# A change to a kernel

A Trainium2 kernel in Tile. Each change is traced through the code before it is run; then its result is given, and at the end why.

## The inputs

From the reference program:

~~~python
D_MODEL = 1024
BATCH = 1
SEQ = 1024
DEPTH = 2
N_MIXERS = 2
N_MLA_LAYERS = (DEPTH + 1) // 2
N_DIFF_LAYERS = DEPTH // 2
MLA_NOPE = 128
MLA_ROPE = 64
MLA_V = 128
MLA_HEADS = D_MODEL // MLA_V
MLA_Q_LORA = 384
MLA_KV_LORA = 256
MLA_ROPE_THETA = 10000.0
DIFF_HEAD_DIM = 64
DIFF_HEADS = D_MODEL // (2 * DIFF_HEAD_DIM)
DIFF_ROT_DIM = DIFF_HEAD_DIM // 4
ROPE_THETA = 500000.0
D_FF = 4 * D_MODEL
Q_BLOCK = 128
DEEPNORM_ALPHA = (2 * DEPTH) ** 0.25
DEEPNORM_BETA = (8 * DEPTH) ** -0.25
LN_EPS = 1e-5
RMS_EPS = 1e-6
kernel_name = "hybrid_mla_diffattn_deepnorm"
_drawn_inputs = setup_inputs
def setup_inputs(seed: int = 0) -> dict:
    key = jax.random.key(seed)
    ks = jax.random.split(key, 24)
    f32 = jnp.float32
    nrm = lambda k, shape, scale: jax.random.normal(k, shape, f32) * scale
    na, nd, L = N_MLA_LAYERS, N_DIFF_LAYERS, DEPTH
    x = jax.random.normal(ks[0], (BATCH, SEQ, D_MODEL), f32)
    offsets = jax.random.randint(ks[1], (BATCH, 1), 0, 4096, dtype=jnp.int32)
    positions = (jnp.arange(SEQ, dtype=jnp.int32)[None, :] + offsets).astype(jnp.int32)
    return {
        "x": x,
        "positions": positions,
        "ln_mix_g": 1.0 + nrm(ks[2], (L, D_MODEL), 0.02),
        "ln_mix_b": nrm(ks[3], (L, D_MODEL), 0.02),
        "mla_w_dq": nrm(ks[4], (na, D_MODEL, MLA_Q_LORA), D_MODEL ** -0.5),
        "mla_q_norm": 1.0 + nrm(ks[5], (na, MLA_Q_LORA), 0.02),
        "mla_w_uq": nrm(ks[6], (na, MLA_Q_LORA, MLA_HEADS * (MLA_NOPE + MLA_ROPE)), MLA_Q_LORA ** -0.5),
        "mla_w_dkv": nrm(ks[7], (na, D_MODEL, MLA_KV_LORA + MLA_ROPE), D_MODEL ** -0.5),
        "mla_kv_norm": 1.0 + nrm(ks[8], (na, MLA_KV_LORA), 0.02),
        "mla_w_ukv": nrm(ks[9], (na, MLA_KV_LORA, MLA_HEADS * (MLA_NOPE + MLA_V)), MLA_KV_LORA ** -0.5),
        "mla_w_o": nrm(ks[10], (na, MLA_HEADS * MLA_V, D_MODEL), DEEPNORM_BETA * (MLA_HEADS * MLA_V) ** -0.5),
        "diff_w_qkv": nrm(ks[11], (nd, D_MODEL, 3 * DIFF_HEADS * 2 * DIFF_HEAD_DIM), D_MODEL ** -0.5),
        "diff_lambda_q1": nrm(ks[12], (nd, DIFF_HEAD_DIM), 0.1),
        "diff_lambda_k1": nrm(ks[13], (nd, DIFF_HEAD_DIM), 0.1),
        "diff_lambda_q2": nrm(ks[14], (nd, DIFF_HEAD_DIM), 0.1),
        "diff_lambda_k2": nrm(ks[15], (nd, DIFF_HEAD_DIM), 0.1),
        "diff_subln": 1.0 + nrm(ks[16], (nd, 2 * DIFF_HEAD_DIM), 0.02),
        "diff_w_o": nrm(ks[17], (nd, DIFF_HEADS * 2 * DIFF_HEAD_DIM, D_MODEL), DEEPNORM_BETA * D_MODEL ** -0.5),
        "ln_ffn_g": 1.0 + nrm(ks[18], (L, D_MODEL), 0.02),
        "ln_ffn_b": nrm(ks[19], (L, D_MODEL), 0.02),
        "ffn_w_up": nrm(ks[20], (L, D_MODEL, D_FF), D_MODEL ** -0.5),
        "ffn_w_down": nrm(ks[21], (L, D_FF, D_MODEL), DEEPNORM_BETA * D_FF ** -0.5),
    }
def setup_inputs(seed=0):
    import zlib
    import numpy as np
    out = dict(_drawn_inputs(seed))
    spreads = {}
    factors = {'mla_q_norm': 8.0,
     'mla_kv_norm': 8.0,
     'diff_lambda_q1': 3.893,
     'diff_lambda_q2': 8.0,
     'diff_lambda_k2': 3.407,
     'diff_subln': 65.557}
    for name, (base, spread) in spreads.items():
        noise = np.random.default_rng([zlib.crc32(name.encode()), seed]).standard_normal(out[name].shape)
        drawn = base * np.exp(spread * noise) if base else spread * noise
        out[name] = __import__('jax').numpy.asarray(drawn.astype(out[name].dtype))
    for name, factor in factors.items():
        out[name] = (out[name] * factor).astype(out[name].dtype)
    return out
~~~

## The kernel

This version passes the check below.

~~~python
import math
from contextlib import ExitStack
import numpy as np
import concourse.bass as bass
import concourse.tile as tile
from concourse import mybir
from concourse.masks import make_identity
from concourse._compat import with_exitstack
F32 = mybir.dt.float32
F32R = mybir.dt.float32r
BF16 = mybir.dt.bfloat16
I32 = mybir.dt.int32
AF = mybir.ActivationFunctionType
ALU = mybir.AluOpType
AX = mybir.AxisListType
DRAM = bass.MemoryType.DRAM
PSUM = bass.MemoryType.PSUM
P = 128
S = 1024
D = 1024
NT = S // P
KT = D // P
H = 8
DFF = 4096
NF = DFF // P
QL = 384
KVL = 256
RP = 64
MLA_SCALE = (128 + 64) ** -0.5
DIFF_SCALE = 64 ** -0.5
ALPHA = 4 ** 0.25
LAMBDA_INIT = 0.8 - 0.6 * math.exp(-0.3)
LN_EPS = 1e-5
RMS_EPS = 1e-6
NEG = -1e30
MAGIC = 12582912.0
TWO_PI_PARTS = []
_rest = 2 * math.pi
for _ in range(3):
    _e = math.floor(math.log2(_rest)) - 7
    _c = math.floor(_rest / 2.0 ** _e) * 2.0 ** _e
    TWO_PI_PARTS.append(_c)
    _rest -= _c
TWO_PI_PARTS.append(float(np.float32(_rest)))
PI_IN = 3.1415925
def inv_freq_table():
    cols = []
    for d, theta in ((64, 10000.0), (16, 500000.0)):
        e = -(np.arange(0, d, 2, dtype=np.float32) / np.float32(d))
        cols.append((np.float64(theta) ** e.astype(np.float64)).astype(np.float32))
    return np.concatenate(cols)[None, :]
@with_exitstack
def trunk(ctx: ExitStack, tc: tile.TileContext, a: dict, inv_freq: bass.AP, out: bass.AP):
    nc = tc.nc
    ctx.enter_context(nc.allow_non_contiguous_dma(reason="weight column blocks"))
    def pool(name, bufs=1, **kw):
        return tc.tile_pool(name=name, bufs=bufs, **kw)
    def phase_pool(stack, name, bufs=1, side="left"):
        return stack.enter_context(pool(name, bufs, side=side, reuse_waits="tile"))
    cp = ctx.enter_context(pool("const"))
    xtp = ctx.enter_context(pool("xt", 8))
    wp = ctx.enter_context(pool("w"))
    sm = ctx.enter_context(pool("small", 4))
    dram = ctx.enter_context(pool("dram", 1, space=DRAM))
    ps = ctx.enter_context(pool("ps", 2, space=PSUM))
    def ps_wide(name):
        return ps.tile([P, 1024], F32, tag="s", name=name)
    def ps_tp(name):
        return ps.tile([P, 512], F32, tag="tp", name=name)
    def ps_mm(name):
        return ps.tile([P, 512], F32, tag="mm", name=name)
    def f(t):
        return t.bitcast(F32)
    ident = cp.tile([P, P], F32, name="ident")
    make_identity(nc, ident)
    ident_r = cp.tile([P, P], F32R, name="ident_r")
    nc.vector.tensor_copy(out=ident_r, in_=ident)
    ident_b = cp.tile([P, P], BF16, name="ident_b")
    nc.vector.tensor_copy(out=ident_b, in_=ident)
    mask_b = cp.tile([P, P], BF16, name="mask_b")
    nc.gpsimd.memset(mask_b, 0.0)
    nc.gpsimd.affine_select(
        out=mask_b, in_=mask_b, pattern=[[-1, P]], compare_op=ALU.is_ge, fill=NEG, base=0, channel_multiplier=1
    )
    ones_r = cp.tile([P, P], F32R, name="ones_r")
    nc.vector.memset(f(ones_r), 1.0)
    def consts(name, values):
        t = cp.tile([P, len(values)], F32, name=name)
        for n, v in enumerate(values):
            nc.vector.memset(t[:, n : n + 1], v)
        return t
    eps_t = consts("eps_t", [LN_EPS, RMS_EPS])
    def bcast(src, n, name, p_, tag):
        t = p_.tile([P, n], F32, name=name, tag=tag)
        nc.gpsimd.dma_start(out=t, in_=src.to_broadcast([P, n]))
        return t
    NFR = 40
    trig_s = cp.tile([P, NT, NFR], F32, name="trig_s")
    trig_c = cp.tile([P, NT, NFR], F32, name="trig_c")
    with pool("trig") as tg:
        pos_i = tg.tile([P, NT], I32, name="pos_i")
        nc.sync.dma_start(out=pos_i, in_=a["positions"].rearrange("o (i p) -> p (o i)", p=P))
        frq = bcast(inv_freq, NFR, "frq", tg, "frq")
        pos_f = tg.tile([P, NT], F32, name="pos_f")
        nc.vector.tensor_copy(out=pos_f, in_=pos_i)
        ang = tg.tile([P, NT, NFR], F32, name="ang")
        nc.vector.tensor_tensor(
            out=ang,
            in0=pos_f.unsqueeze(2).to_broadcast([P, NT, NFR]),
            in1=frq.unsqueeze(1).to_broadcast([P, NT, NFR]),
            op=ALU.mult,
        )
        for shift, dst, nm in ((0.0, trig_s, "s"), (0.25, trig_c, "c")):
            n = tg.tile([P, NT, NFR], F32, name=f"n_{nm}")
            nc.vector.tensor_scalar(
                out=n, in0=ang, scalar1=1.0 / (2 * math.pi), scalar2=shift, op0=ALU.mult, op1=ALU.add
            )
            nc.vector.tensor_scalar(out=n, in0=n, scalar1=MAGIC, scalar2=None, op0=ALU.add)
            nc.vector.tensor_scalar(out=n, in0=n, scalar1=-MAGIC, scalar2=None, op0=ALU.add)
            r = tg.tile([P, NT, NFR], F32, name=f"r_{nm}")
            src = ang
            for c in TWO_PI_PARTS:
                nc.vector.scalar_tensor_tensor(out=r, in0=n, scalar=-c, in1=src, op0=ALU.mult, op1=ALU.add)
                src = r
            if shift:
                nc.vector.tensor_scalar(out=r, in0=r, scalar1=math.pi / 2, scalar2=None, op0=ALU.add)
            nc.vector.tensor_scalar(out=r, in0=r, scalar1=PI_IN, scalar2=-PI_IN, op0=ALU.min, op1=ALU.max)
            sin_ins = nc.scalar.activation(dst, r, AF.Sin)
    with tc.issue_after(sin_ins.ins):
        nc.scalar.preload_act_table_set("natural_log_exp_and_others")
    def split(hi, lo, src, scale=None):
        nc.scalar.copy(out=hi, in_=src)
        nc.vector.tensor_tensor(out=lo, in0=src, in1=f(hi), op=ALU.subtract)
    def rstd_of(ms, col, name):
        y = sm.tile([P, 1], F32, tag="rs_y", name=f"y_{name}")
        r = sm.tile([P, 1], F32, tag="rs_r", name=f"r_{name}")
        t = sm.tile([P, 1], F32, tag="rs_t", name=f"t_{name}")
        nc.vector.tensor_tensor(out=y, in0=ms, in1=eps_t[:, col : col + 1], op=ALU.add)
        nc.scalar.activation(t, y, AF.Ln)
        nc.scalar.activation(r, t, AF.Exp, scale=-0.5)
        nc.vector.tensor_tensor(out=t, in0=r, in1=r, op=ALU.mult)
        nc.vector.scalar_tensor_tensor(out=t, in0=t, scalar=-0.5, in1=y, op0=ALU.mult, op1=ALU.mult)
        nc.vector.scalar_tensor_tensor(out=r, in0=t, scalar=1.5, in1=r, op0=ALU.add, op1=ALU.mult)
        return r
    def load_split(src, dims, name, hi=None, lo=None, p_=None, tag="ws", bufs=6):
        raw = wp.tile([P] + dims, F32, tag="raw", name=f"{name}_raw", bufs=3)
        if isinstance(src, list):
            for n, part in enumerate(src):
                nc.sync.dma_start(out=raw[:, n], in_=part)
        else:
            nc.sync.dma_start(out=raw, in_=src)
        if hi is None:
            hi = p_.tile([P] + dims, F32R, tag=tag, name=f"{name}_hi", bufs=bufs)
            lo = p_.tile([P] + dims, F32R, tag=tag, name=f"{name}_lo", bufs=bufs)
        split(hi, lo, raw)
        return hi, lo
    def mm3(dst, terms, first=True, last=True):
        n = len(terms)
        for m, (l, r) in enumerate(terms):
            nc.tensor.matmul(dst, l, r, start=first and m == 0, stop=last and m == n - 1)
    def p3(lh, ll, rh, rl):
        return [(lh, rh), (lh, rl), (ll, rh)]
    def new_xt(c, nm):
        return [
            [xtp.tile([P, 4, 512], F32R, tag="xt", name=f"xt_{nm}{c}{hf}{w}") for w in "hl"] for hf in range(2)
        ]
    def transpose_in(src, xt_c, ii, nm):
        for hf in range(2):
            pt = ps_tp(f"tp_{nm}{hf}").rearrange("p (k q) -> p k q", k=4)
            for k in range(4):
                kk = hf * 4 + k
                nc.tensor.transpose(out=pt[:, k, :], in_=src[:, kk * P : (kk + 1) * P], identity=ident)
            hi, lo = xt_c[hf]
            split(hi[:, :, ii * P : (ii + 1) * P], lo[:, :, ii * P : (ii + 1) * P], pt)
    def xs(xt, kk, i0, n):
        c = i0 // 512
        hi, lo = xt[c][kk // 4]
        o = i0 % 512
        return hi[:, kk % 4, o : o + n], lo[:, kk % 4, o : o + n]
    def layernorm(xrow, g, b, nm):
        st = sm.tile([P, 2, 6], F32, tag="bnst", name=f"st_{nm}")
        mv = sm.tile([P, 2], F32, tag="bnmv", name=f"mv_{nm}")
        for k in range(2):
            nc.vector.bn_stats(out=st[:, k, :], in_=xrow[:, k * 512 : (k + 1) * 512])
        nc.vector.bn_aggr(out=mv, in_=st)
        r = rstd_of(mv[:, 1:2], 0, f"ln_{nm}")
        nm_r = sm.tile([P, 1], F32, tag="nmr", name=f"nmr_{nm}")
        nc.vector.scalar_tensor_tensor(out=nm_r, in0=mv[:, 0:1], scalar=-1.0, in1=r, op0=ALU.mult, op1=ALU.mult)
        nc.scalar.activation(xrow, xrow, AF.Identity, scale=r, bias=nm_r)
        nc.gpsimd.tensor_tensor(out=xrow, in0=xrow, in1=g, op=ALU.mult)
        nc.vector.tensor_tensor(out=xrow, in0=xrow, in1=b, op=ALU.add)
    ot_d = dram.tile([2, H, P, S], F32, name="ot_d")
    x1_d = dram.tile([S, D], F32, name="x1_d")
    def softmax_exp(sps, nk, p_, nm, bufs):
        nmx = sm.tile([P, 1], F32, tag="nmx", name=f"nmx_{nm}")
        nc.vector.tensor_reduce(out=nmx, in_=sps[:, :nk], axis=AX.X, op=ALU.max, negate=True)
        pe = p_.tile([P, 1024], F32, tag="p", name=f"p_{nm}", bufs=bufs)
        sume = sm.tile([P, 1], F32, tag="sume", name=f"sume_{nm}")
        nc.scalar.activation(pe[:, :nk], sps[:, :nk], AF.Exp, bias=nmx, accum_out=sume)
        rec = sm.tile([P, 1], F32, tag="rec", name=f"rec_{nm}")
        nc.vector.reciprocal(rec, sume)
        return pe, rec
    def scores(sps, i, pairs):
        nk = (i + 1) * P
        for c0 in range(0, nk, 512):
            n = max(256, min(512, nk - c0))
            dst = sps[:, c0 : c0 + n]
            diag = c0 <= i * P < c0 + 512
            for m, (q_, k_) in enumerate(pairs):
                nc.tensor.matmul(dst, q_, k_[:, c0 : c0 + n], start=m == 0, stop=m == len(pairs) - 1)
                if m == 0 and diag:
                    nc.tensor.matmul(sps[:, i * P : (i + 1) * P], ident_b, mask_b, start=False, stop=False)
    def pv_pair(u, ptiles, v_of, p_, nm, bufs):
        av = ps_mm(f"av_{nm}")[:, :256]
        nj = 2 * u + 2
        for jj in range(u + 1):
            pt = ps_tp(f"pt_{nm}_{jj}").rearrange("p (j q) -> p j q", j=2)
            for j2 in range(2):
                for q2 in range(2):
                    j = 2 * jj + j2
                    nc.tensor.transpose(
                        out=pt[:, j2, q2 * P : (q2 + 1) * P], in_=ptiles[q2][:, j * P : (j + 1) * P], identity=ident
                    )
            hi = p_.tile([P, 2, 256], F32R, tag="pt", name=f"pth_{nm}_{jj}", bufs=bufs)
            lo = p_.tile([P, 2, 256], F32R, tag="pt", name=f"ptl_{nm}_{jj}", bufs=bufs)
            split(hi, lo, pt)
            for j2 in range(2):
                j = 2 * jj + j2
                vh, vl = v_of(j)
                mm3(av, p3(vh, vl, hi[:, j2, :], lo[:, j2, :]), first=j == 0, last=j == nj - 1)
        return av
    def weave(main, fill, lead=1.0):
        tm = sum(c for c, _ in main) or 1.0
        tf = sum(c for c, _ in fill) or 1.0
        dm = df = 0.0
        main, fill = list(main), list(fill)
        while main or fill:
            if fill and (not main or df / tf * lead <= dm / tm):
                c, step = fill.pop(0)
                df += c
            else:
                c, step = main.pop(0)
                dm += c
            step()
    def attention(score_tile, pv_unit, filler, lead):
        cs = [(i + 1) * 1.0 for i in range(NT)]
        cp_ = [(u + 1) * 3.0 for u in range(4)]
        score_tile(0, 0)
        score_tile(0, 1)
        for h in range(H):
            seg = []
            for u in range(4):
                nxt = (h, 2 * u + 2) if u < 3 else (h + 1, 0)
                if nxt[0] < H:
                    seg.append((cs[nxt[1]], lambda nxt=nxt: score_tile(*nxt)))
                seg.append((cp_[u], lambda u=u: pv_unit(h, u)))
                if nxt[0] < H:
                    seg.append((cs[nxt[1] + 1], lambda nxt=nxt: score_tile(nxt[0], nxt[1] + 1)))
            last = 3 if h + 1 < H else 1
            weave(seg[:-last], filler(h + 1) if h + 1 < H else [], lead)
            for _, step in seg[-last:]:
                step()
    with ExitStack() as ml:
        ws = phase_pool(ml, "mla_ws")
        mp = phase_pool(ml, "mla", side="right")
        cT = [mp.tile([P, 5, S], F32R, name=f"cT_{w}") for w in "hl"]
        kA = mp.tile([P, S], F32R, name="kA")
        kB = mp.tile([P, S], F32R, name="kB")
        with ExitStack() as mas:
            ma = phase_pool(mas, "mla_a")
            xt = [new_xt(c, "a") for c in range(2)]
            def load_x(i):
                xn = wp.tile([P, D], F32, tag="raw", name=f"xin_{i}", bufs=3)
                nc.sync.dma_start(out=xn, in_=a["x"][0, i * P : (i + 1) * P, :])
                transpose_in(xn, xt[i // 4], i % 4, f"xin{i}")
            load_x(0)
            wdq, wdkv = [], []
            for k in range(0, KT, 2):
                for nm, wt, wd in (("mla_w_dq", wdq, QL), ("mla_w_dkv", wdkv, KVL + RP)):
                    src = a[nm][0, k * P : (k + 2) * P, :].rearrange("(k p) n -> p k n", p=P)
                    in_ws = nm == "mla_w_dq" and k < 4
                    hl = load_split(
                        src,
                        [2, wd],
                        f"{nm}{k}",
                        p_=ws if in_ws else ma,
                        tag="ws" if in_ws else nm,
                        bufs=6 if in_ws else (4 if nm == "mla_w_dq" else 8),
                    )
                    wt.append(hl)
                if k == 2:
                    load_x(1)
            g_bc = ma.tile([P, QL + KVL], F32, name="g_bc")
            nc.gpsimd.dma_start(out=g_bc[:, :QL], in_=a["mla_q_norm"].to_broadcast([P, QL]))
            nc.gpsimd.dma_start(out=g_bc[:, QL:], in_=a["mla_kv_norm"].to_broadcast([P, KVL]))
            nc.vector.tensor_scalar(
                out=g_bc[:, :QL], in0=g_bc[:, :QL], scalar1=MLA_SCALE, scalar2=None, op0=ALU.mult
            )
            for i in range(NT):
                if i + 2 < NT:
                    load_x(i + 2)
                cn = ma.tile([P, 640], F32, tag="cn", name=f"cn_{i}", bufs=2)
                pkv = None
                for nm, wt, wd, o, nn in (("q", wdq, QL, 0, QL), ("kv", wdkv, KVL + RP, QL, KVL)):
                    pd = ps_mm(f"d{nm}_{i}")[:, :wd]
                    for k in range(KT):
                        xh, xl = xs(xt, k, i * P, P)
                        wh, wl = (t[:, k % 2, :] for t in wt[k // 2])
                        mm3(pd, p3(xh, xl, wh, wl), first=k == 0, last=k == KT - 1)
                    ssq = sm.tile([P, 1], F32, tag="ssq", name=f"ssq{nm}_{i}")
                    nc.scalar.activation(cn[:, o : o + nn], pd[:, :nn], AF.Square, accum_out=ssq)
                    ms = sm.tile([P, 1], F32, tag="ms", name=f"ms{nm}_{i}")
                    nc.vector.tensor_scalar(out=ms, in0=ssq, scalar1=1.0 / nn, scalar2=None, op0=ALU.mult)
                    r = rstd_of(ms, 1, f"{nm}{i}")
                    nc.vector.scalar_tensor_tensor(
                        out=cn[:, o : o + nn],
                        in0=pd[:, :nn],
                        scalar=r,
                        in1=g_bc[:, o : o + nn],
                        op0=ALU.mult,
                        op1=ALU.mult,
                    )
                    pkv = pd
                kr = ma.tile([P, RP], F32, tag="kr", name=f"kr_{i}", bufs=2)
                tmp = ma.tile([P, 4, 32], F32, tag="ktmp", name=f"ktmp_{i}", bufs=2)
                x1, x2 = pkv[:, KVL : KVL + 32], pkv[:, KVL + 32 : KVL + 64]
                cs, sn = trig_c[:, i, :32], trig_s[:, i, :32]
                nc.vector.tensor_tensor(out=tmp[:, 0, :], in0=x1, in1=cs, op=ALU.mult)
                nc.vector.tensor_tensor(out=tmp[:, 1, :], in0=x2, in1=sn, op=ALU.mult)
                nc.vector.tensor_tensor(out=tmp[:, 2, :], in0=x2, in1=cs, op=ALU.mult)
                nc.vector.tensor_tensor(out=tmp[:, 3, :], in0=x1, in1=sn, op=ALU.mult)
                nc.gpsimd.tensor_tensor(out=kr[:, :32], in0=tmp[:, 0, :], in1=tmp[:, 1, :], op=ALU.subtract)
                nc.gpsimd.tensor_tensor(out=kr[:, 32:], in0=tmp[:, 2, :], in1=tmp[:, 3, :], op=ALU.add)
                z = ma.tile([P, 3, RP], F32R, tag="kz", name=f"kz_{i}", bufs=2)
                nc.scalar.copy(out=z[:, 0, :], in_=kr)
                nc.vector.tensor_tensor(out=z[:, 1, :], in0=kr, in1=f(z[:, 0, :]), op=ALU.subtract)
                nc.scalar.copy(out=z[:, 2, :], in_=f(z[:, 0, :]))
                pt = ps_tp(f"kt{i}")
                for k, dst in ((0, kA), (1, kB)):
                    nc.tensor.transpose(
                        out=pt[:, k * P : (k + 1) * P].bitcast(F32R),
                        in_=z[:, k : k + 2, :].rearrange("p a r -> p (a r)"),
                        identity=ident_r,
                    )
                    nc.scalar.copy(out=dst[:, i * P : (i + 1) * P], in_=pt[:, k * P : (k + 1) * P])
                for k0, nb in ((0, 3), (3, 2)):
                    pt = ps_tp(f"ct{i}_{k0}").rearrange("p (k q) -> p k q", k=4)
                    for k in range(nb):
                        nc.tensor.transpose(
                            out=pt[:, k, :], in_=cn[:, (k0 + k) * P : (k0 + k + 1) * P], identity=ident
                        )
                    sl = (slice(None), slice(k0, k0 + nb), slice(i * P, (i + 1) * P))
                    split(cT[0][sl], cT[1][sl], pt[:, :nb, :])
        ah = phase_pool(ml, "mla_h")
        wuq = a["mla_w_uq"][0].rearrange("(k p) (h r) -> p k h r", p=P, h=H)
        wukv = a["mla_w_ukv"][0].rearrange("(k p) n -> p k n", p=P)
        P_BUFS, PT_BUFS = 4, 8
        qr = {}
        vv = {}
        qn, kn = {}, {}
        wq, wk = {}, {}
        pts = {}
        def rope_steps(half):
            st = {}
            def start():
                st["w"] = load_split(
                    [wuq[:, k, 4 * half : 4 * half + 4, 128:192] for k in range(3)], [3, 4, RP], f"wuqr{half}", p_=ws
                )
                for g in (2 * half, 2 * half + 1):
                    qr[g] = xtp.tile([P, 2, S], F32R, tag="xt", name=f"qr_{g}")
            def tile_(i):
                pq = ps_mm(f"qr{half}_{i}")[:, :256]
                tk = slice(i * P, (i + 1) * P)
                for k in range(3):
                    wh, wl = (t[:, k].rearrange("p h r -> p (h r)") for t in st["w"])
                    mm3(pq, p3(cT[0][:, k, tk], cT[1][:, k, tk], wh, wl), first=k == 0, last=k == 2)
                pq = pq.rearrange("p (h r) -> p h r", h=4)
                x1, x2 = pq[:, :, :32], pq[:, :, 32:]
                cs = trig_c[:, i, :32].unsqueeze(1).to_broadcast([P, 4, 32])
                sn = trig_s[:, i, :32].unsqueeze(1).to_broadcast([P, 4, 32])
                tmp = ah.tile([P, 4, 4, 32], F32, tag="p", name=f"qtmp{half}_{i}", bufs=P_BUFS)
                nc.vector.tensor_tensor(out=tmp[:, 0], in0=x1, in1=cs, op=ALU.mult)
                nc.vector.tensor_tensor(out=tmp[:, 1], in0=x2, in1=sn, op=ALU.mult)
                nc.vector.tensor_tensor(out=tmp[:, 2], in0=x2, in1=cs, op=ALU.mult)
                nc.vector.tensor_tensor(out=tmp[:, 3], in0=x1, in1=sn, op=ALU.mult)
                nc.gpsimd.tensor_tensor(out=tmp[:, 0], in0=tmp[:, 0], in1=tmp[:, 1], op=ALU.subtract)
                nc.gpsimd.tensor_tensor(out=tmp[:, 2], in0=tmp[:, 2], in1=tmp[:, 3], op=ALU.add)
                z = ah.tile([P, 4, 2, 2, 32], F32R, tag="pt", name=f"qz{half}_{i}", bufs=PT_BUFS)
                for part, src in ((0, tmp[:, 0]), (1, tmp[:, 2])):
                    nc.scalar.copy(out=z[:, :, 0, part, :], in_=src)
                    nc.vector.tensor_tensor(
                        out=z[:, :, 1, part, :], in0=src, in1=f(z[:, :, 0, part, :]), op=ALU.subtract
                    )
                zf = z.rearrange("p h w a r -> p h (w a r)")
                pt = ps_tp(f"qt{half}_{i}").rearrange("p (k q) -> p k q", k=4)
                for k in range(4):
                    nc.tensor.transpose(out=pt[:, k, :].bitcast(F32R), in_=zf[:, k, :], identity=ident_r)
                nc.vector.tensor_copy(out=qr[2 * half][:, :, tk], in_=pt[:, 0:2, :])
                nc.scalar.copy(out=qr[2 * half + 1][:, :, tk], in_=pt[:, 2:4, :])
            return [(0.1, start)] + [(1.0, lambda i=i: tile_(i)) for i in range(NT)]
        def proj_steps(h):
            g, hh = divmod(h, 2)
            steps = []
            def load():
                wq[g] = load_split([wuq[:, k, 2 * g : 2 * g + 2, :128] for k in range(3)], [3, 2, P], f"wuq{g}", p_=ws)
                wk[g] = load_split(wukv[:, :, g * 512 : (g + 1) * 512], [2, 512], f"wukv{g}", p_=ws)
                for h2 in (2 * g, 2 * g + 1):
                    vv[h2] = xtp.tile([P, 2, NT, P], F32R, tag="xt", name=f"v{h2}")
            def value(i):
                vwh, vwl = (t.rearrange("p k (h r) -> p k h r", h=2)[:, :, :, 128:] for t in wk[g])
                pv = ps_mm(f"v{g}_{i}").rearrange("p (j h n) -> p j h n", j=2, h=2)
                for j in range(2):
                    tk = slice((i + j) * P, (i + j + 1) * P)
                    for k in range(2):
                        mm3(
                            pv[:, j],
                            p3(cT[0][:, 3 + k, tk], cT[1][:, 3 + k, tk], vwh[:, k], vwl[:, k]),
                            first=k == 0,
                            last=k == 1,
                        )
                for h2 in range(2):
                    t = vv[2 * g + h2]
                    split(t[:, 0, i : i + 2, :], t[:, 1, i : i + 2, :], pv[:, :, h2, :])
            def alloc():
                qn[h] = xtp.tile([P, 2, S], F32R, tag="xt", name=f"qn{h}")
                kn[h] = ah.tile([P, 2, S], F32R, tag="kn", name=f"kn{h}", bufs=2)
            def chunk(c, dst, w, off, nk, nm):
                ck = slice(c * 512, (c + 1) * 512)
                pq = ps_mm(f"{nm}{h}_{c}")
                for k in range(nk):
                    mm3(
                        pq,
                        p3(w[0](k), w[1](k), cT[0][:, off + k, ck], cT[1][:, off + k, ck]),
                        first=k == 0,
                        last=k == nk - 1,
                    )
                split(dst[:, 0, ck], dst[:, 1, ck], pq)
            if hh == 0:
                steps.append((0.1, load))
            steps.append((0.0, alloc))
            for c in range(2):
                steps.append(
                    (
                        1.3,
                        lambda c=c: chunk(
                            c, kn[h], [lambda k, t=t: t[:, k, hh * 256 : hh * 256 + P] for t in wk[g]], 3, 2, "kn"
                        ),
                    )
                )
                steps.append(
                    (2.0, lambda c=c: chunk(c, qn[h], [lambda k, t=t: t[:, k, hh, :] for t in wq[g]], 0, 3, "qn"))
                )
            if hh == 0:
                for i in range(0, NT, 2):
                    steps.append((1.3, lambda i=i: value(i)))
            return steps
        def mla_score(h, i):
            g, hh = divmod(h, 2)
            q_ = slice(i * P, (i + 1) * P)
            nk = (i + 1) * P
            sps = ps_wide(f"s{h}_{i}")
            qh, ql, kh, kl = qn[h][:, 0, q_], qn[h][:, 1, q_], kn[h][:, 0, :], kn[h][:, 1, :]
            qrh = qr[g][:, hh, q_]
            scores(sps, i, [(qh, kh), (qh, kl), (ql, kh), (qrh, kA), (qrh, kB)])
            pe, rec = softmax_exp(sps, nk, ah, f"{h}_{i}", P_BUFS)
            nc.gpsimd.tensor_scalar(
                out=pe[:, :nk], in0=pe[:, :nk], scalar1=rec, scalar2=1.0, op0=ALU.mult, op1=ALU.mult
            )
            if i % 2 == 0:
                nc.gpsimd.memset(pe[:, nk : nk + P], 0.0)
            pts[h, i] = pe
        def mla_pv(h, u):
            av = pv_pair(
                u,
                [pts.pop((h, 2 * u)), pts.pop((h, 2 * u + 1))],
                lambda j: (vv[h][:, 0, j, :], vv[h][:, 1, j, :]),
                ah,
                f"{h}_{u}",
                PT_BUFS,
            )
            ob = sm.tile([P, 256], F32, tag="ob", name=f"ob{h}_{u}", bufs=2)
            nc.scalar.copy(out=ob, in_=av)
            nc.sync.dma_start(out=ot_d[0, h, :, u * 256 : (u + 1) * 256], in_=ob)
        def mla_filler(h):
            return proj_steps(h) + (rope_steps(1) if h == 3 else [])
        for _, step in rope_steps(0) + proj_steps(0):
            step()
        attention(mla_score, mla_pv, mla_filler, 1.0)
    def mixer_out_and_ffn(layer, w_o, x_src, ffn_dst, nm):
        with ExitStack() as fs:
            ws = phase_pool(fs, f"ws{nm}")
            fp = phase_pool(fs, f"ffn{nm}")
            X = [fp.tile([P, D], F32, name=f"X{nm}{i}") for i in range(NT)]
            gb = {}
            xt = [None, None]
            with ExitStack() as os_:
                op = phase_pool(os_, f"op{nm}", side="right")
                wo = []
                for k in range(KT):
                    src = w_o[k * P : (k + 1) * P, :]
                    if k < 3:
                        wo.append(load_split(src, [D], f"wo{nm}{k}", p_=ws))
                    else:
                        wo.append(load_split(src, [D], f"wo{nm}{k}", p_=op, tag="wo", bufs=10))
                for key in ("g", "b"):
                    gb["m" + key] = bcast(a[f"ln_mix_{key}"][layer : layer + 1, :], D, f"lnm{key}{nm}", fp, key)
                for i in range(NT):
                    ot = wp.tile([P, H, P], F32, tag="raw", name=f"ot{nm}{i}", bufs=3)
                    nc.sync.dma_start(
                        out=ot, in_=ot_d[layer, :, :, i * P : (i + 1) * P].rearrange("h p q -> p h q")
                    )
                    nc.sync.dma_start(out=X[i], in_=x_src[i * P : (i + 1) * P, :])
                    oh, ol = [], []
                    for hf in range(2):
                        hs_ = slice(hf * 4, hf * 4 + 4)
                        oh.append(op.tile([P, 4, P], F32R, tag="ot", name=f"oth{nm}{i}{hf}", bufs=6))
                        ol.append(op.tile([P, 4, P], F32R, tag="ot", name=f"otl{nm}{i}{hf}", bufs=6))
                        split(oh[hf], ol[hf], ot[:, hs_, :])
                    py = ps_wide(f"o{nm}{i}")
                    for k in range(KT):
                        lh, ll = oh[k // 4][:, k % 4, :], ol[k // 4][:, k % 4, :]
                        for nh in range(2):
                            ns = slice(nh * 512, (nh + 1) * 512)
                            mm3(py[:, ns], p3(lh, ll, wo[k][0][:, ns], wo[k][1][:, ns]), first=k == 0, last=k == KT - 1)
                    nc.vector.scalar_tensor_tensor(
                        out=X[i], in0=X[i], scalar=ALPHA, in1=py, op0=ALU.mult, op1=ALU.add
                    )
                    layernorm(X[i], gb["mg"], gb["mb"], f"m{nm}{i}")
                    if i % 4 == 0:
                        xt[i // 4] = new_xt(i // 4, f"f{nm}")
                    transpose_in(X[i], xt[i // 4], i % 4, f"f{nm}{i}")
            hp = phase_pool(fs, f"h{nm}", side="right")
            for key in ("g", "b"):
                gb["f" + key] = bcast(a[f"ln_ffn_{key}"][layer : layer + 1, :], D, f"lnf{key}{nm}", fp, key)
            wu = a["ffn_w_up"][layer].rearrange("(k p) n -> p k n", p=P)
            xt_n = [None, None]
            G = 2
            for fg in range(0, NF, G):
                hs, wd = [], []
                for fb in range(fg, fg + G):
                    uh, ul = load_split(wu[:, :, fb * P : (fb + 1) * P], [KT, P], f"wu{nm}{fb}", p_=ws)
                    wd.append(
                        load_split(
                            a["ffn_w_down"][layer, fb * P : (fb + 1) * P, :], [D], f"wd{nm}{fb}", tag="wd", p_=hp
                        )
                    )
                    ph = ps_wide(f"h{nm}{fb}")
                    for c in range(2):
                        for k in range(KT):
                            xh, xl = xs(xt, k, c * 512, 512)
                            mm3(
                                ph[:, c * 512 : (c + 1) * 512],
                                p3(uh[:, k, :], ul[:, k, :], xh, xl),
                                first=k == 0,
                                last=k == KT - 1,
                            )
                    hr = hp.tile([P, S], F32, tag="hr", name=f"hr{nm}{fb}", bufs=1)
                    nc.scalar.activation(hr, ph, AF.Relu)
                    nc.vector.tensor_tensor(out=hr, in0=hr, in1=hr, op=ALU.mult)
                    hh = hp.tile([P, S], F32R, tag="h", name=f"hh{nm}{fb}", bufs=6)
                    hl = hp.tile([P, S], F32R, tag="h", name=f"hl{nm}{fb}", bufs=6)
                    split(hh, hl, hr)
                    hs.append((hh, hl))
                last = fg == NF - G
                for i in range(NT):
                    tk = slice(i * P, (i + 1) * P)
                    for nh in range(2):
                        ns = slice(nh * 512, (nh + 1) * 512)
                        py = ps_mm(f"y{nm}{fg}{i}{nh}") if nh or last else ps_tp(f"y{nm}{fg}{i}{nh}")
                        for m in range(G):
                            mm3(
                                py,
                                p3(hs[m][0][:, tk], hs[m][1][:, tk], wd[m][0][:, ns], wd[m][1][:, ns]),
                                first=m == 0,
                                last=m == G - 1,
                            )
                        if fg == 0:
                            nc.vector.scalar_tensor_tensor(
                                out=X[i][:, ns], in0=X[i][:, ns], scalar=ALPHA, in1=py, op0=ALU.mult, op1=ALU.add
                            )
                        else:
                            nc.vector.tensor_tensor(out=X[i][:, ns], in0=X[i][:, ns], in1=py, op=ALU.add)
                    if last:
                        layernorm(X[i], gb["fg"], gb["fb"], f"f{nm}{i}")
                        nc.sync.dma_start(out=ffn_dst[tk, :], in_=X[i])
                        if layer == 0:
                            if i % 4 == 0:
                                xt_n[i // 4] = new_xt(i // 4, f"n{nm}")
                            transpose_in(X[i], xt_n[i // 4], i % 4, f"n{nm}{i}")
            return xt_n
    xt1 = mixer_out_and_ffn(0, a["mla_w_o"][0], a["x"][0], x1_d, "A")
    with ExitStack() as df:
        ws1 = phase_pool(df, "diff_ws")
        pp = phase_pool(df, "diff_p")
        dp = phase_pool(df, "diff", side="right")
        D_P_BUFS, D_PT_BUFS = 4, 6
        lamv = dp.tile([P, 4, 64], F32, name="lamv")
        for n, key in enumerate(("q1", "k1", "q2", "k2")):
            nc.gpsimd.dma_start(out=lamv[:, n, :], in_=a[f"diff_lambda_{key}"].to_broadcast([P, 64]))
        ldot = dp.tile([P, 2], F32, name="ldot")
        for n in range(2):
            nc.vector.tensor_tensor(
                out=lamv[:, 2 * n, :], in0=lamv[:, 2 * n, :], in1=lamv[:, 2 * n + 1, :], op=ALU.mult
            )
            nc.vector.tensor_reduce(out=ldot[:, n : n + 1], in_=lamv[:, 2 * n, :], axis=AX.X, op=ALU.add)
        nc.scalar.activation(ldot, ldot, AF.Exp)
        nlam = dp.tile([P, 1], F32, name="nlam")
        nc.vector.tensor_tensor(out=nlam, in0=ldot[:, 1:2], in1=ldot[:, 0:1], op=ALU.subtract)
        nc.vector.tensor_scalar(out=nlam, in0=nlam, scalar1=-LAMBDA_INIT, scalar2=None, op0=ALU.add)
        gsub = dp.tile([P, 1], F32, name="gsub")
        nc.sync.dma_start(out=gsub, in_=a["diff_subln"].rearrange("o p -> p o"))
        nc.vector.tensor_scalar(out=gsub, in0=gsub, scalar1=1.0 - LAMBDA_INIT, scalar2=None, op0=ALU.mult)
        wqkv = a["diff_w_qkv"][0].rearrange("(k p) (t h n) -> p k t h n", p=P, t=3, h=H)
        w3, qT, kAT, kBT, dv, dpts = {}, {}, {}, {}, {}, {}
        def qkv_load(h):
            w3[h] = []
            for k in range(0, KT, 2):
                hl = load_split(
                    [wqkv[:, k + kk, :, h, :] for kk in range(2)], [2, 3, P], f"wqkv{h}{k}", p_=ws1, bufs=8
                )
                w3[h].append([t.rearrange("p k t n -> p k (t n)") for t in hl])
        def qkv_alloc(h):
            qT[h] = dp.tile([P, 2, S], F32R, tag="qT", name=f"qT{h}", bufs=2)
            kAT[h] = dp.tile([P, 2, S], F32R, tag="kAT", name=f"kAT{h}", bufs=2)
            kBT[h] = dp.tile([P, 2, S], F32R, tag="kBT", name=f"kBT{h}", bufs=2)
            dv[h] = dp.tile([P, 2, NT, P], F32R, tag="v", name=f"dv{h}", bufs=2)
        def qkv_tile(h, i):
            tk = slice(i * P, (i + 1) * P)
            pq = ps_mm(f"qkv{h}_{i}")[:, :384]
            for k in range(KT):
                xh, xl = xs(xt1, k, i * P, P)
                wh, wl = (t[:, k % 2, :] for t in w3[h][k // 2])
                mm3(pq, p3(xh, xl, wh, wl), first=k == 0, last=k == KT - 1)
            qk = dp.tile([P, 4, 64], F32, tag="qk", name=f"qk{h}_{i}", bufs=1)
            nc.scalar.mul(qk[:, :2, :], pq[:, :128].rearrange("p (m r) -> p m r", m=2), DIFF_SCALE)
            nc.scalar.copy(out=qk[:, 2:, :], in_=pq[:, 128:256].rearrange("p (m r) -> p m r", m=2))
            split(dv[h][:, 0, i, :], dv[h][:, 1, i, :], pq[:, 256:384])
            cs = trig_c[:, i, 32:40].unsqueeze(1).to_broadcast([P, 4, 8])
            sn = trig_s[:, i, 32:40].unsqueeze(1).to_broadcast([P, 4, 8])
            x1, x2 = qk[:, :, 0:8], qk[:, :, 8:16]
            tmp = dp.tile([P, 4, 4, 8], F32, tag="rtmp", name=f"rtmp{h}_{i}", bufs=1)
            nc.vector.tensor_tensor(out=tmp[:, 0], in0=x1, in1=cs, op=ALU.mult)
            nc.vector.tensor_tensor(out=tmp[:, 1], in0=x2, in1=sn, op=ALU.mult)
            nc.vector.tensor_tensor(out=tmp[:, 2], in0=x2, in1=cs, op=ALU.mult)
            nc.vector.tensor_tensor(out=tmp[:, 3], in0=x1, in1=sn, op=ALU.mult)
            nc.vector.tensor_tensor(out=x1, in0=tmp[:, 0], in1=tmp[:, 1], op=ALU.subtract)
            nc.vector.tensor_tensor(out=x2, in0=tmp[:, 2], in1=tmp[:, 3], op=ALU.add)
            z = dp.tile([P, 4, 3, 64], F32R, tag="dz", name=f"dz{h}_{i}", bufs=1)
            nc.scalar.copy(out=z[:, :, 0, :], in_=qk)
            nc.vector.tensor_tensor(out=z[:, :, 1, :], in0=qk, in1=f(z[:, :, 0, :]), op=ALU.subtract)
            nc.scalar.copy(out=z[:, 2:4, 2, :], in_=f(z[:, 2:4, 0, :]))
            pt = ps_tp(f"dt{h}_{i}").rearrange("p (k q) -> p k q", k=4)
            for k in range(4):
                nc.tensor.transpose(
                    out=pt[:, k, :].bitcast(F32R),
                    in_=z[:, k, 0:2, :].rearrange("p w r -> p (w r)"),
                    identity=ident_r,
                )
            nc.scalar.copy(out=qT[h][:, :, tk], in_=pt[:, 0:2, :])
            nc.vector.tensor_copy(out=kAT[h][:, :, tk], in_=pt[:, 2:4, :])
            pt = ps_tp(f"dt2{h}_{i}").rearrange("p (k q) -> p k q", k=4)
            for k in range(2):
                nc.tensor.transpose(
                    out=pt[:, k, :].bitcast(F32R),
                    in_=z[:, 2 + k, 1:3, :].rearrange("p w r -> p (w r)"),
                    identity=ident_r,
                )
            nc.scalar.copy(out=kBT[h][:, :, tk], in_=pt[:, 0:2, :])
        def qkv_steps(h):
            steps = [(0.0, lambda: qkv_alloc(h))]
            steps += [(1.0, lambda i=i: qkv_tile(h, i)) for i in range(NT)]
            if h + 1 < H:
                steps.append((0.0, lambda: qkv_load(h + 1)))
            return steps
        def diff_score(h, i):
            q_ = slice(i * P, (i + 1) * P)
            nk = (i + 1) * P
            pes = []
            for m in range(2):
                sps = ps_wide(f"ds{h}_{i}_{m}")
                scores(sps, i, [(qT[h][:, m, q_], kAT[h][:, m, :]), (qT[h][:, m, q_], kBT[h][:, m, :])])
                pes.append(softmax_exp(sps, nk, pp, f"d{h}_{i}_{m}", D_P_BUFS))
            (p1, r1), (p2, r2) = pes
            c2 = sm.tile([P, 1], F32, tag="c2", name=f"c2_{h}_{i}")
            nc.vector.tensor_tensor(out=c2, in0=r2, in1=nlam, op=ALU.mult)
            nc.gpsimd.tensor_scalar(
                out=p2[:, :nk], in0=p2[:, :nk], scalar1=c2, scalar2=1.0, op0=ALU.mult, op1=ALU.mult
            )
            nc.vector.scalar_tensor_tensor(
                out=p1[:, :nk], in0=p1[:, :nk], scalar=r1, in1=p2[:, :nk], op0=ALU.mult, op1=ALU.add
            )
            if i % 2 == 0:
                nc.gpsimd.memset(p1[:, nk : nk + P], 0.0)
            dpts[h, i] = p1
        def diff_pv(h, u):
            av = pv_pair(
                u,
                [dpts.pop((h, 2 * u)), dpts.pop((h, 2 * u + 1))],
                lambda j: (dv[h][:, 0, j, :], dv[h][:, 1, j, :]),
                pp,
                f"d{h}_{u}",
                D_PT_BUFS,
            )
            ob = sm.tile([P, 256], F32, tag="ob", name=f"dob{h}_{u}", bufs=2)
            nc.scalar.copy(out=ob, in_=av)
            sq = pp.tile([P, 256], F32, tag="pt", name=f"sq{h}_{u}", bufs=D_PT_BUFS)
            nc.vector.tensor_tensor(out=sq, in0=ob, in1=ob, op=ALU.mult)
            sqs = pp.tile([P, 2, 256], F32R, tag="pt", name=f"sqs{h}_{u}", bufs=D_PT_BUFS)
            split(sqs[:, 0, :], sqs[:, 1, :], sq)
            pm = ps_mm(f"ms{h}_{u}")[:, :256]
            for w in range(2):
                nc.tensor.matmul(pm, ones_r, sqs[:, w, :], start=w == 0, stop=w == 1)
            nc.scalar.activation(sq, pm, AF.Ln, scale=1.0 / P, bias=eps_t[:, 1:2])
            nc.scalar.activation(sq, sq, AF.Exp, scale=-0.5)
            nc.vector.scalar_tensor_tensor(out=ob, in0=ob, scalar=gsub, in1=sq, op0=ALU.mult, op1=ALU.mult)
            nc.sync.dma_start(out=ot_d[1, h, :, u * 256 : (u + 1) * 256], in_=ob)
        qkv_load(0)
        for _, step in qkv_steps(0):
            step()
        attention(diff_score, diff_pv, qkv_steps, 0.9)
    mixer_out_and_ffn(1, a["diff_w_o"][0], x1_d, out[0], "B")
_INS = [
    "x", "positions", "ln_mix_g", "ln_mix_b", "mla_w_dq", "mla_q_norm", "mla_w_uq", "mla_w_dkv", "mla_kv_norm",
    "mla_w_ukv", "mla_w_o", "diff_w_qkv", "diff_lambda_q1", "diff_lambda_k1", "diff_lambda_q2", "diff_lambda_k2",
    "diff_subln", "diff_w_o", "ln_ffn_g", "ln_ffn_b", "ffn_w_up", "ffn_w_down",
]
def kernel(**inputs):
    import concourse.bacc as bacc
    from concourse.bass_utils import run_bass_kernel_spmd
    nc = bacc.Bacc("TRN2", target_bir_lowering=False, num_devices=1)
    arrays, aps = {}, {}
    host = {name: np.ascontiguousarray(inputs[name]) for name in _INS}
    host["inv_freq"] = inv_freq_table()
    for name, arr in host.items():
        arrays[f"in_{name}_dram"] = arr
        aps[name] = nc.dram_tensor(
            f"in_{name}_dram", arr.shape, mybir.dt.from_np(arr.dtype), kind="ExternalInput"
        ).ap()
    out = nc.dram_tensor("out_0_dram", (1, S, D), F32, kind="ExternalOutput").ap()
    inv_freq = aps.pop("inv_freq")
    with tile.TileContext(nc) as tc:
        trunk(tc, aps, inv_freq, out)
    r = run_bass_kernel_spmd(nc, [arrays], core_ids=[0])
    return r.results[0]["out_0_dram"]
~~~

## The check

Each version is built for the chip and then run in the instruction-level simulator with its race detector on. The run must end, and the outputs must be finite and agree with the reference within bounds. A version can fail by a data race, a semaphore race, a deadlock, NaN or inf, wrong values, a read of memory that it has not written, or a refusal by the build. The simulator fills memory that was never written with NaN and refuses most reads of bytes that still belong to an earlier tile. Tile gives a tile its slot at its first write; tiles of one tag take their slots in the order in which the code first writes them, while other ready work may be reordered; a deadlock over slots is found when the kernel is built.

## Change 1, to the kernel above

~~~diff
--- before.py
+++ after.py
@@ -213,7 +213,7 @@
     def pv_pair(u, ptiles, v_of, p_, nm, bufs):
         av = ps_mm(f"av_{nm}")[:, :256]
         nj = 2 * u + 2
-        for jj in range(u + 1):
+        def transposed(jj):
             pt = ps_tp(f"pt_{nm}_{jj}").rearrange("p (j q) -> p j q", j=2)
             for j2 in range(2):
                 for q2 in range(2):
@@ -224,6 +224,10 @@
             hi = p_.tile([P, 2, 256], F32R, tag="pt", name=f"pth_{nm}_{jj}", bufs=bufs)
             lo = p_.tile([P, 2, 256], F32R, tag="pt", name=f"ptl_{nm}_{jj}", bufs=bufs)
             split(hi, lo, pt)
+            return hi, lo
+        ahead = transposed(0)
+        for jj in range(u + 1):
+            (hi, lo), ahead = ahead, transposed(jj + 1) if jj < u else None
             for j2 in range(2):
                 j = 2 * jj + j2
                 vh, vl = v_of(j)
@@ -252,10 +256,9 @@
             for u in range(4):
                 nxt = (h, 2 * u + 2) if u < 3 else (h + 1, 0)
                 if nxt[0] < H:
-                    seg.append((cs[nxt[1]], lambda nxt=nxt: score_tile(*nxt)))
+                    for d in range(2):
+                        seg.append((cs[nxt[1] + d], lambda nxt=nxt, d=d: score_tile(nxt[0], nxt[1] + d)))
                 seg.append((cp_[u], lambda u=u: pv_unit(h, u)))
-                if nxt[0] < H:
-                    seg.append((cs[nxt[1] + 1], lambda nxt=nxt: score_tile(nxt[0], nxt[1] + 1)))
             last = 3 if h + 1 < H else 1
             weave(seg[:-last], filler(h + 1) if h + 1 < H else [], lead)
             for _, step in seg[-last:]:
@@ -593,7 +596,7 @@
         ws1 = phase_pool(df, "diff_ws")
         pp = phase_pool(df, "diff_p")
         dp = phase_pool(df, "diff", side="right")
-        D_P_BUFS, D_PT_BUFS = 4, 6
+        D_P_BUFS, D_PT_BUFS = 6, 6
         lamv = dp.tile([P, 4, 64], F32, name="lamv")
         for n, key in enumerate(("q1", "k1", "q2", "k2")):
             nc.gpsimd.dma_start(out=lamv[:, n, :], in_=a[f"diff_lambda_{key}"].to_broadcast([P, 64]))
@@ -611,7 +614,7 @@
         nc.sync.dma_start(out=gsub, in_=a["diff_subln"].rearrange("o p -> p o"))
         nc.vector.tensor_scalar(out=gsub, in0=gsub, scalar1=1.0 - LAMBDA_INIT, scalar2=None, op0=ALU.mult)
         wqkv = a["diff_w_qkv"][0].rearrange("(k p) (t h n) -> p k t h n", p=P, t=3, h=H)
-        w3, qT, kAT, kBT, dv, dpts = {}, {}, {}, {}, {}, {}
+        w3, qT, kT, dv, dpts, dz = {}, {}, {}, {}, {}, {}
         def qkv_load(h):
             w3[h] = []
             for k in range(0, KT, 2):
@@ -620,9 +623,7 @@
                 )
                 w3[h].append([t.rearrange("p k t n -> p k (t n)") for t in hl])
         def qkv_alloc(h):
-            qT[h] = dp.tile([P, 2, S], F32R, tag="qT", name=f"qT{h}", bufs=2)
-            kAT[h] = dp.tile([P, 2, S], F32R, tag="kAT", name=f"kAT{h}", bufs=2)
-            kBT[h] = dp.tile([P, 2, S], F32R, tag="kBT", name=f"kBT{h}", bufs=2)
+            kT[h] = dp.tile([P, 2, S], F32R, tag="kT", name=f"kT{h}", bufs=2)
             dv[h] = dp.tile([P, 2, NT, P], F32R, tag="v", name=f"dv{h}", bufs=2)
         def qkv_tile(h, i):
             tk = slice(i * P, (i + 1) * P)
@@ -631,54 +632,62 @@
                 xh, xl = xs(xt1, k, i * P, P)
                 wh, wl = (t[:, k % 2, :] for t in w3[h][k // 2])
                 mm3(pq, p3(xh, xl, wh, wl), first=k == 0, last=k == KT - 1)
-            qk = dp.tile([P, 4, 64], F32, tag="qk", name=f"qk{h}_{i}", bufs=1)
+            qk = dp.tile([P, 4, 64], F32, tag="qk", name=f"qk{h}_{i}", bufs=2)
             nc.scalar.mul(qk[:, :2, :], pq[:, :128].rearrange("p (m r) -> p m r", m=2), DIFF_SCALE)
             nc.scalar.copy(out=qk[:, 2:, :], in_=pq[:, 128:256].rearrange("p (m r) -> p m r", m=2))
             split(dv[h][:, 0, i, :], dv[h][:, 1, i, :], pq[:, 256:384])
             cs = trig_c[:, i, 32:40].unsqueeze(1).to_broadcast([P, 4, 8])
             sn = trig_s[:, i, 32:40].unsqueeze(1).to_broadcast([P, 4, 8])
             x1, x2 = qk[:, :, 0:8], qk[:, :, 8:16]
-            tmp = dp.tile([P, 4, 4, 8], F32, tag="rtmp", name=f"rtmp{h}_{i}", bufs=1)
+            tmp = dp.tile([P, 4, 4, 8], F32, tag="rtmp", name=f"rtmp{h}_{i}", bufs=2)
             nc.vector.tensor_tensor(out=tmp[:, 0], in0=x1, in1=cs, op=ALU.mult)
             nc.vector.tensor_tensor(out=tmp[:, 1], in0=x2, in1=sn, op=ALU.mult)
             nc.vector.tensor_tensor(out=tmp[:, 2], in0=x2, in1=cs, op=ALU.mult)
             nc.vector.tensor_tensor(out=tmp[:, 3], in0=x1, in1=sn, op=ALU.mult)
             nc.vector.tensor_tensor(out=x1, in0=tmp[:, 0], in1=tmp[:, 1], op=ALU.subtract)
             nc.vector.tensor_tensor(out=x2, in0=tmp[:, 2], in1=tmp[:, 3], op=ALU.add)
-            z = dp.tile([P, 4, 3, 64], F32R, tag="dz", name=f"dz{h}_{i}", bufs=1)
+            z = dp.tile([P, 4, 3, 64], F32R, tag="dz", name=f"dz{h}_{i}", bufs=2)
             nc.scalar.copy(out=z[:, :, 0, :], in_=qk)
             nc.vector.tensor_tensor(out=z[:, :, 1, :], in0=qk, in1=f(z[:, :, 0, :]), op=ALU.subtract)
-            nc.scalar.copy(out=z[:, 2:4, 2, :], in_=f(z[:, 2:4, 0, :]))
-            pt = ps_tp(f"dt{h}_{i}").rearrange("p (k q) -> p k q", k=4)
-            for k in range(4):
+            nc.scalar.copy(out=z[:, 0:2, 2, :], in_=f(z[:, 0:2, 0, :]))
+            dz[h, i] = z
+        def qk_transposed(h, i):
+            z = dz.pop((h, i))
+            qT[h, i] = dp.tile([P, 4, P], F32R, tag="qT", name=f"qT{h}_{i}", bufs=10)
+            pt = ps_tp(f"dq{h}_{i}").rearrange("p (k q) -> p k q", k=4)
+            for m in range(2):
+                for w in range(2):
+                    nc.tensor.transpose(
+                        out=pt[:, 2 * m + w, :].bitcast(F32R),
+                        in_=z[:, m, w : w + 2, :].rearrange("p w r -> p (w r)"),
+                        identity=ident_r,
+                    )
+            nc.scalar.copy(out=qT[h, i], in_=pt)
+            pt = ps_tp(f"dk{h}_{i}").rearrange("p (k q) -> p k q", k=4)
+            for m in range(2):
                 nc.tensor.transpose(
-                    out=pt[:, k, :].bitcast(F32R),
-                    in_=z[:, k, 0:2, :].rearrange("p w r -> p (w r)"),
+                    out=pt[:, m, :].bitcast(F32R),
+                    in_=z[:, 2 + m, 0:2, :].rearrange("p w r -> p (w r)"),
                     identity=ident_r,
                 )
-            nc.scalar.copy(out=qT[h][:, :, tk], in_=pt[:, 0:2, :])
-            nc.vector.tensor_copy(out=kAT[h][:, :, tk], in_=pt[:, 2:4, :])
-            pt = ps_tp(f"dt2{h}_{i}").rearrange("p (k q) -> p k q", k=4)
-            for k in range(2):
-                nc.tensor.transpose(
-                    out=pt[:, k, :].bitcast(F32R),
-                    in_=z[:, 2 + k, 1:3, :].rearrange("p w r -> p (w r)"),
-                    identity=ident_r,
-                )
-            nc.scalar.copy(out=kBT[h][:, :, tk], in_=pt[:, 0:2, :])
+            nc.vector.tensor_copy(out=kT[h][:, :, i * P : (i + 1) * P], in_=pt[:, 0:2, :])
         def qkv_steps(h):
             steps = [(0.0, lambda: qkv_alloc(h))]
-            steps += [(1.0, lambda i=i: qkv_tile(h, i)) for i in range(NT)]
+            for i in range(NT):
+                steps.append((1.0, lambda i=i: qkv_tile(h, i)))
+                if i > 0:
+                    steps.append((0.1, lambda i=i: qk_transposed(h, i - 1)))
             if h + 1 < H:
                 steps.append((0.0, lambda: qkv_load(h + 1)))
+            steps.append((0.1, lambda: qk_transposed(h, NT - 1)))
             return steps
         def diff_score(h, i):
-            q_ = slice(i * P, (i + 1) * P)
             nk = (i + 1) * P
             pes = []
+            q = qT.pop((h, i))
             for m in range(2):
                 sps = ps_wide(f"ds{h}_{i}_{m}")
-                scores(sps, i, [(qT[h][:, m, q_], kAT[h][:, m, :]), (qT[h][:, m, q_], kBT[h][:, m, :])])
+                scores(sps, i, [(q[:, 2 * m, :], kT[h][:, m, :]), (q[:, 2 * m + 1, :], kT[h][:, m, :])])
                 pes.append(softmax_exp(sps, nk, pp, f"d{h}_{i}_{m}", D_P_BUFS))
             (p1, r1), (p2, r2) = pes
             c2 = sm.tile([P, 1], F32, tag="c2", name=f"c2_{h}_{i}")
~~~

### Trace

1. The diff, hunk by hunk.
- `pv_pair`: `transposed(jj)` allocates a `tp` PSUM tile and two `pt` SBUF tiles. Block jj+1 is transposed before the matmuls of block jj.
- `attention`: both next score tiles are queued before `pv_unit(h, u)`, for both mixers. This touches tag `p`.
- `D_P_BUFS` goes from 4 to 6. MLA's `P_BUFS, PT_BUFS = 4, 8` is unchanged.
- The dicts and `qkv_alloc`: `qT`, `kAT`, `kBT` become `kT` (2 bufs) and per-tile `qT` (10 bufs).
- `qkv_tile`: `qk`, `rtmp`, `dz` get 2 bufs, and z column 2 now copies the q half.
- `qk_transposed`: new, run one tile late.
- `diff_score`: q operands come from `qT.pop((h, i))`.

2. `pv_pair` trips. For u=0, `transposed(0)` runs, then `ahead` is None. For u=3, blocks 0 and 1 are made before the matmuls of block 0, then 2, and so on, ending with block 3 and None. The conditional binds as `(ahead, (transposed(jj+1) if ...))`, so the tuple unpacks correctly. At most 4 `pt` tiles are live, against 8 and 6. `tp` has 2 bufs and each tile is emptied by its own `split`. `first=j == 0` and `last=j == nj - 1` keep one accumulation group in `av`, and the transposes write other banks. Nothing is wrong here.

3. `diff_score` arithmetic. z for q is (hi, lo, hi). w=0 gives [qh; ql] and w=1 gives [ql; qh] on partitions. `kT` holds [kh; kl]. The sums are qh·kh + ql·kl and ql·kh + qh·kl, so all four products are present. The mask is added once, at m == 0. The transpose reads `z[:, m, w : w + 2, :]`, with m in 0..1; column 2 of those is written by `z[:, 0:2, 2, :]`. For k, columns 0 and 1 of blocks 2..3 are written. Every byte read has a writer, and the `qT` copy covers all four blocks of pt.

4. Diff slots. `dz`: z(i-1) and z(i) are live when `qk_transposed(h, i - 1)` runs, which is 2 of 2. z(7) is retired by the final step before the next head. `p`: `diff_score` needs two tiles. At score 3, p1 of tiles 0, 1 and 2 are held plus the new pair, making 5 of 6. `qT`: the weave starts with 6 old tiles. With main fraction x, about 9.8x of the filler cost is emitted; after score 3 (x = 0.137) there are 4 old and about 2 new, after score 5 there are 2 old and about 4 to 5 new, and after score 7 there are 0 old and at most 8 new. This stays below 10.

5. Diff space, where growth is qT +4 KiB, k −16, p +8, qk +1, rtmp +0.5, dz +3, so +0.5 KiB. In bytes, with small tiles padded to 32 B:
- const 4640, xt 65536, raw 12288, small 3712: 86176.
- ws1 8 × 3072 = 24576: 110752.
- pp 24576 + 12288: 147616.
- dp: qT 20480, kT 16384, v 16384, qk 2048, rtmp 1024, dz 6144, lamv 1024, three small 96: 63584.
- Total 211200, against about 208 KiB = 212992. It fits by about 1,600 B.

6. MLA slots for tag `p`, `bufs=P_BUFS` = 4. Each `mla_score` holds one `pe` until the transposes of its `mla_pv`. After scores 0..3 and before pv 0, four are live. After pv 0 two are free, and scores 4 and 5 fill them. The score tiles alone fit exactly. Does anything else use the tag? Yes: in rope's `tile_`, `tmp = ah.tile([P, 4, 4, 32], F32, tag="p", ... bufs=P_BUFS)`. Before the change the order score, pv, score held at most 3 before a pv, with the fourth score tile coming only after the release.

7. Does a rope tile land between a second score and its pv? `mla_filler(3)` adds `rope_steps(1)`, woven during h=2. Filler cost: proj_steps(3) has hh=1, so alloc 0.0, then 1.3, 2.0, 1.3, 2.0 = 6.6. Rope is 0.1 + 8, so tf = 14.7. Main is `seg[:-3]`: s2 3, s3 4, pv0 3, s4 5, s5 6, pv1 6, s6 7, s7 8, pv2 9, so tm = 51.

Weave, with a fill step taken when df/14.7 ≤ dm/51:
- alloc, kn chunk 0 (df 1.3, 0.088); s2 (dm 3, 0.059); s3 (7, 0.137).
- qn chunk 0 (3.3, 0.224); pv0 (10, 0.196); s4 (15, 0.294).
- kn chunk 1 (4.6, 0.313); s5 (21, 0.412); qn chunk 1 (6.6, 0.449); pv1 (27, 0.529).
- start (6.7, 0.456); tile 0 (7.7, 0.524); tile 1 (8.7, 0.592); s6 (34, 0.667).
- tile 2 (9.7, 0.660); tile 3 (10.7, 0.728); s7 (42, 0.824).
- tile 4 (11.7, 0.796); tile 5 (12.7, 0.864); then pv2.

So rope tiles 4 and 5 are emitted after s7 and before pv2.

8. State at rope tile 4. pv1 released pe(2,2) and pe(2,3). Live are pe(2,4), pe(2,5), pe(2,6), pe(2,7), which is all four slots. Tiles 0 to 3 had a free slot, since at most three `pe` were live. `tmp` of `qtmp1_4` is the next tile of tag `p`, and its first write needs one of these four. The earliest release is by pv2's transposes, `in_=ptiles[q2][:, j * P : (j + 1) * P]`, of pe(2,4) and pe(2,5).

9. Can pv2's transposes be moved ahead of the blocked `tmp`, as independent ready work? They write `ps_tp("pt_2_2_0")`, tag `tp`. Rope tile 4 names `ps_tp("qt1_4")` earlier in the code, and tiles of one tag get their first write in code order. `qt1_4` is first written by transposes of `zf`, z is made from `tmp[:, 0]` and `tmp[:, 2]`, and `tmp` waits for the slot. The cycle: `qtmp1_4` waits for pe(2,4) or pe(2,5) to be released, the release waits for pv2's transposes, these wait for their turn at `tp` behind `qt1_4`, and `qt1_4` waits for `qtmp1_4`. A second free `tp` bank does not help, because the turn is what is missing.

10. Remaining places. `rope_steps(0)` runs before attention, with no `pe` held, so it is unaffected. The tail s(h+1,0), s(h+1,1), pv3 holds four `pe` with no filler between. At h=7 the dropped `nxt` leaves pv3 alone, matching `last` = 1.

11. Weighing. The diff rewrite looks numerically sound and fits the space. The attention reorder uses all four MLA `p` slots, and the weave for h=2 places a fifth claimant before the release. This follows from fixed costs, not from timing, so it should be met on every schedule while the kernel is built. The forecast is a slot deadlock.

Verdict before the run: it deadlocks (chance of passing: 4 in 100).

### Result

The version deadlocked.

~~~text
DeadlockException: Deadlock detected!
Tile wuq3_hi_3777 (needed by I-3779, InstTensorCopy from kernel.py::132) is waiting for a slot of tag 'ws' of pool 'mla_ws' (bufs=6); all of that tag's slots are held by wukv2_hi_2991, wukv2_lo_2992, wuq2_hi_2985, wuq2_lo_2986, wuqr1_hi_2558, wuqr1_lo_2559.
Tile woA1_raw_4870 (needed by I-4871, InstDMACopy from kernel.py::151) is waiting for a slot of tag 'raw' of pool 'w' (bufs=3); all of that tag's slots are held by woA0_raw_4864, wukv3_raw_3781, wuq3_raw_3773.
Tile qtmp1_4_2731 (needed by I-2732, InstTensorTensor from kernel.py::385) is waiting for a slot of tag 'p' of pool 'mla_h' (bufs=4); all of that tag's slots are held by p_2_4_2472, p_2_5_2502, p_2_6_2636, p_2_7_2715.
Tile s3_2_2997 (needed by I-2998, InstMatmult from kernel.py::210) is waiting for a slot of tag 's' of pool 'ps' (bufs=2); all of that tag's slots are held by s3_0_2886, s3_1_2902.
If the tiles on a line above must be live at the same time, raise bufs= for their tag or give some of them another tag.
  line 750, in kernel: with tile.TileContext(nc) as tc:
~~~

## Trying a fix

Steps 6 to 9 found this fault: qtmp1_4 waits for tag 'p' (bufs=4), held by p_2_4 to p_2_7, because both scores precede pv2. Moving tmp to tag 'pt', whose slots hold 2048 B too, costs nothing; a fifth 'p' buffer adds 4096 B to about 209056 of about 212,800.

~~~diff
--- before.py
+++ after.py
@@ -382,5 +382,5 @@
                 cs = trig_c[:, i, :32].unsqueeze(1).to_broadcast([P, 4, 32])
                 sn = trig_s[:, i, :32].unsqueeze(1).to_broadcast([P, 4, 32])
-                tmp = ah.tile([P, 4, 4, 32], F32, tag="p", name=f"qtmp{half}_{i}", bufs=P_BUFS)
+                tmp = ah.tile([P, 4, 4, 32], F32, tag="pt", name=f"qtmp{half}_{i}", bufs=PT_BUFS)
                 nc.vector.tensor_tensor(out=tmp[:, 0], in0=x1, in1=cs, op=ALU.mult)
                 nc.vector.tensor_tensor(out=tmp[:, 1], in0=x2, in1=sn, op=ALU.mult)
~~~

In code order no pt tile outlives its step: a rope tile holds tmp and z, a pv unit at most four, against eight slots. Tag p then peaks at exactly four score tiles, always followed by a pv. The ws, raw and s waits should go with the cycle. MLA space stays unchanged. The remaining risk is the diff phase, which the deadlock hid: its qT, dz and p counts recounted within their limits. Chance of passing: 89 in 100.

The patched version passed the check.

The run confirms that with `tmp` under `tag="pt"` the kernel builds and passes the simulator's check; it was not run on a chip. The patch cures the fault and keeps the new score order. It adds no space, but rope's `tmp` now shares the eight `pt` slots with `z` and the PV tiles. The same line serves `rope_steps(0)`, so no other place needs mending. No run tested the other hunks alone.

## Why change 1 failed

The deciding rule, from the stated check, is that tiles of one tag are first written in code order, so a later PV unit cannot take its turn at a tag ahead of the rope tile. That the turn at `tp` closes the cycle is likely. In the passing kernel the order was score, PV, score. At most three `pe` were live where filler preceded a PV, which left a slot for `tmp`.

On a chip. The build stops while the instructions are being ordered, so no program exists and nothing reaches a chip.

The trace in hindsight. The forecast was right, and by the right cause. Steps 7 to 9 decided it.

Step 4 is false in two counts. "about 2 new" after score 3 should be 0: only `qkv_tile` 0 and 1 have been emitted by then. "about 4 to 5 new" after score 5 should be 2: filler cost 4.2 covers `qk_transposed` 0 and 1. The bound of 10 still holds.

The result confirms the slot wait. The `tp` link of step 9 remains likely, since no line of the message names it. The patched version passed with the diff rewrite unaltered, which settles its slots and space.

To carry over. When a reorder lets producers run further ahead of the unit that frees their slots, count the live tiles of each tag at every point where woven filler can land. Include the filler tiles that share the tag.
